# A change to a kernel

A Trainium2 kernel in raw Bass. Each change is traced through the code before it is run; then its result is given, and at the end why.

## The inputs

From the reference program:

~~~python
D_MODEL = 1024
BATCH = 1
SEQ = 512
DEPTH = 1
CHUNK = 64
SB_BLOCK = 128
SB_HEADS = 8
SB_HEAD_DIM = 64
SB_WIDTH = SB_HEADS * SB_HEAD_DIM
RET_HEADS = 8
RET_QK_DIM = 64
RET_V_DIM = 128
RET_QK_WIDTH = RET_HEADS * RET_QK_DIM
RET_V_WIDTH = RET_HEADS * RET_V_DIM
IN_COLS = 3 * SB_WIDTH + 2 * RET_QK_WIDTH + 2 * RET_V_WIDTH
N_BRANCHES = 2
ROPE_BASE = 10000.0
N_GROUPS = 4
EXPERTS_PER_GROUP = 4
N_EXPERTS = N_GROUPS * EXPERTS_PER_GROUP
TOP_K_IN_GROUP = 2
D_FF_EXPERT = 512
EPS = 1e-6
HEAD_DIM = 64
MIX_WIDTH = D_MODEL
N_HEADS_A = (MIX_WIDTH // 2) // HEAD_DIM
N_HEADS_B = (MIX_WIDTH // 2) // HEAD_DIM
D_NOPE = HEAD_DIM
D_ROPE = HEAD_DIM // 2
KV_RANK = 2 * HEAD_DIM
V_DIM = HEAD_DIM
IDX_HEADS = 8
IDX_DIM = HEAD_DIM
TOPK_MAX = 256
Q_BLOCK = 128
DILATED_PATTERNS = ((128, 1), (512, 4), (2048, 16))
CROSS_HEADS = 4
CROSS_HEAD_DIM = D_MODEL // CROSS_HEADS
MEM_TOKENS = 256
D_FF = 4 * D_MODEL
ROPE_THETA = 10000.0
NORM_EPS = 1e-6
_drawn_inputs = setup_inputs
def setup_inputs(seed=0):
    out = dict(first_inputs(seed))
    for name, value in second_inputs(seed + 1).items():
        if name != "x":
            out[name + "_2"] = value
    return out
def setup_inputs(seed=0):
    import zlib
    import numpy as np
    out = dict(_drawn_inputs(seed))
    spreads = {}
    factors = {'b_gate': 3.686,
     'ret_norm_g': 3.066,
     'b_group_router': 3.861,
     'b_expert_router': 4.508,
     'norm_mix_g_2': 3.004,
     'kv_norm_g_2': 8.0,
     'norm_cross_g_2': 8.0,
     'norm_mem_g_2': 8.0,
     'norm_mlp_g_2': 9.664,
     'norm_final_g_2': 7.425}
    for name, (base, spread) in spreads.items():
        noise = np.random.default_rng([zlib.crc32(name.encode()), seed]).standard_normal(out[name].shape)
        drawn = base * np.exp(spread * noise) if base else spread * noise
        out[name] = __import__('jax').numpy.asarray(drawn.astype(out[name].dtype))
    for name, factor in factors.items():
        out[name] = (out[name] * factor).astype(out[name].dtype)
    return out
~~~

## The kernel

This version passes the check below. Parts that the changes do not touch are left out, as marked.

~~~python
import numpy as np
import concourse.bass as bass
from concourse import mybir
F32 = mybir.dt.float32
FR = mybir.dt.float32r
I32 = mybir.dt.int32
U32 = mybir.dt.uint32
ACT = mybir.ActivationFunctionType
ALU = mybir.AluOpType
AX = mybir.AxisListType
P = 128
D = 1024
S = 512
KT = D // P
TB = S // P
HEADS = 8
HD = 64
RV = 128
NG, NE = 4, 16
NR = NG + NE
FF = 512
MEM = 256
# ... lines 23 to 34 left out
SEG = {512: 0, 384: 512, 128: 896, 256: 1024}
SPAN = 1280
COLS = {}
# ... lines 38 to 59 left out
def build(nc, d):
    BASE = 16512
    def at(name, kb, shape, dt=F32):
        return nc.alloc_sbuf_tensor_at(name, shape, dt, offset=BASE + int(kb * 1024))
    def sem(name):
        return nc.alloc_semaphore(name)
# ... lines 66 to 76 left out
    ones = at("ones", 129.5, [P, P])
    before = at("before", 130, [P, P])
# ... lines 79 to 83 left out
    def col(name, i=0):
        return cols[:, COLS[name] + i:COLS[name] + i + 1]
    psum = nc.alloc_psum_tensor("psum", [P, 8, 512], F32)
# ... lines 87 to 123 left out
    def dense_sync(sp, name, after=None):
# ... lines 125 to 132 left out
    def dense_pool(pool, name, after=None):
# ... lines 134 to 176 left out
        def __init__(self, done, first=0):
# ... lines 178 to 180 left out
    def dense_pe(pe, name, ah, al, n_tok=S, kts=KT, token_major=False, hooks=None,
                 norm=None):
        n, k = turns(name)
        c0, t0, per = FIRST_CHUNK[name], FIRST_TILE[name], per_chunk(name)
        def body(i):
            for b in range(k):
# ... lines 187 to 190 left out
                for m in range(per):
                    j = per * b + m
                    bank = (t0 + j) % 4
                    pe.wait_ge(bank_free, t0 + j + 1 + k * per * i)
                    for kt in range(kts):
                        if norm and j == 0:
                            norm.wait_split(pe, kt + 1)
# ... lines 198 to 201 left out
                        else:
                            mm = three_pass(pe, psum[:, bank, 0:n_tok], wh[:, m, kt, :], wl[:, m, kt, :],
                                            ah[:, kt, 0:n_tok], al[:, kt, 0:n_tok], kt == 0, kt == kts - 1)
# ... lines 205 to 207 left out
        if hooks:
            for i in range(n):
# ... lines 210 to 219 stand in the diff
            self.x, self.gain, self.n, self.hi, self.lo, self.out, self.bank = x, gain, n_tok, hi, lo, out, bank
            self.u, self.a, self.s = norms["sums"], norms["all"], KT * norms["split"]
            norms["sums"] += sums
            norms["all"] += not deferred
            norms["split"] += hi is not None
            w = n_tok * 4 / 1024
# ... lines 226 to 232 stand in the diff
                self.y = [at(f"{tag}_y{b}", y_kb + w * b, [P, n_tok]) for b in range(3)]
        def gain_of(self, kt):
            return col(self.gain, kt) if isinstance(self.gain, str) else self.gain[:, kt:kt + 1]
        def wait_scaled(self, eng, n):
            eng.wait_ge(n_scaled, KT * self.a + n)
        def wait_split(self, eng, n=KT):
            eng.wait_ge(n_low, self.s + n)
# ... lines 240 to 245 left out
        def act_sum(self, act, arrived, meanwhile=None, root=True):
            if root:
                self.warm_up(act)
            for kt in range(KT):
                arrived(act, kt)
                self.square(act, kt)
            if meanwhile:
                meanwhile()
# ... lines 254 to 279 stand in the diff
                a, b = self.sq
            else:
# ... lines 282 to 290 stand in the diff
            else:
                dve.wait_ge(n_inverted, self.u + 1)
            def low(kt):
                dve.wait_ge(n_high, self.s + kt + 1)
                dve.tensor_tensor(self.lo[:, kt, :], self.y[kt % 3][:, :], self.hi[:, kt, :].bitcast(F32),
                                  ALU.subtract).then_inc(n_low, 1)
            for kt in range(KT):
                if self.hi is not None and kt >= 3:
                    dve.wait_ge(n_low, self.s + kt - 2)
                y = self.y[kt % 3][:, :] if self.hi is not None else self.out[:, kt, :]
                dve.scalar_tensor_tensor(out=y, in0=self.x[:, kt, :], scalar=self.gain_of(kt), in1=self.rstd[:, :],
                                         op0=ALU.mult, op1=ALU.mult).then_inc(n_scaled, 1)
# ... lines 303 to 306 left out
        def high_gained(self, act, kt):
            act.activation(self.hi[:, kt, :], self.x[:, kt, :], ACT.Copy, scale=self.gain_of(kt)).then_inc(n_high, 1)
        def low_gained(self, dve, kt):
            dve.wait_ge(n_high, self.s + kt + 1)
            dve.scalar_tensor_tensor(out=self.lo[:, kt, :], in0=self.x[:, kt, :], scalar=self.gain_of(kt),
                                     in1=self.hi[:, kt, :].bitcast(F32), op0=ALU.mult, op1=ALU.subtract)\
               .then_inc(n_low, 1)
        def wait_inverted(self, eng):
            eng.wait_ge(n_inverted, self.u + 1)
        def pe(self, pe):
            pe.wait_ge(n_added, (KT - 1) * (self.u + 1))
            pe.matmul(psum[:, self.bank, 0:self.n], ones[:, :], self.sum[:, :], start=True, stop=True)\
              .then_inc(n_summed, 1)
    dve_step = sem("dve_step")
    steps = {"dve": 0}
    def link(dve, ins):
# ... lines 323 to 329 stand in the diff
            dve.wait_ge(tile_done, t0 + t + 1)
            dve.tensor_tensor(res[:, t, :], res[:, t, :], psum[:, (t0 + t) % 4, :], ALU.add).then_inc(bank_free, 1)
            if norm and t >= 1 and norm.hi is not None:
                norm.low_gained(dve, t - 1)
            if norm and t >= 2:
                norm.add_square(dve, t - 1)
        if norm:
# ... lines 337 to 344 stand in the diff
        for t in range(KT):
            if t % 2 == 1:
                split_hi(act, c0 + 2 + t // 2, t0 + t + 1)
            act.wait_ge(bank_free, t0 + t + 5)
            if gained:
                gained(t)
# ... lines 351 to 356 left out
    x_landed = [sem(f"x_landed{g}") for g in range(4)]
# ... lines 358 to 360 left out
    cols_landed = sem("cols_landed")
# ... lines 362 to 406 left out
    Z = [flat[:, 1536 * b:1536 * b + SPAN] for b in range(2)]
# ... lines 408 to 413 left out
    def sticks_tensor(pe):
        pe.wait_ge(bank_free, FIRST_TILE["gate_sb"] + 4)
        def scores(h):
            r = HD * (h % 2)
            if h >= 2:
                pe.wait_ge(w_done, h - 1)
            for j in range(TB):
                o, n = span(j)
                mm = pe.matmul(Z[h % 2][:, o:o + n], sb_k[r:r + HD, h // 2, j * P:(j + 1) * P],
                               sb_q[r:r + HD, h // 2, j * P:S], start=(j != 3), stop=True, skip_group_check=True)
            mm.then_inc(z_done, 1)
# ... lines 425 to 435 left out
        def values(h):
# ... lines 437 to 453 left out
    def sticks_vector(dve):
# ... lines 455 to 458 left out
        def low(p):
# ... lines 460 to 467 left out
    def sticks_scalar(act):
# ... lines 469 to 482 left out
        def high(p):
# ... lines 484 to 494 left out
    def sticks_gpsimd(pool):
        def mask(buf, done):
            for j in range(TB):
                o, _ = span(j)
                ins = pool.affine_select(out=buf[:, o:o + P], in_=buf[:, o:o + P], compare_op=ALU.is_gt, fill=0.0,
# ... lines 500 to 508 left out
    ret_q = at("ret_q", 144, [P, 4, S])
    ret_k = at("ret_k", 152, [P, 4, S])
# ... lines 511 to 575 left out
    def gate_scalar(act):
        dense_act(act, "gate_sb", lambda e, i, j, bank: e.activation(
            gate[:, bass.ds(4 * i + j, 1), :], psum[:, bank:bank + 1, :], ACT.Sigmoid,
            bias=cols[:, bass.ds(4 * i + j + COLS["bgate"], 1)]).then_inc(bank_free, 1))
# ... lines 580 to 584 left out
    def gate_vector(dve):
        def gated(e, i, j, bank):
            e.wait_ge(tile_done, FIRST_TILE["sb_out"] + j + 1)
            e.tensor_tensor(mix[:, j, :], psum[:, bank, :], gate[:, j, :], ALU.mult).then_inc(bank_free, 1)
        dve.wait_ge(bank_free, FIRST_TILE["sb_out"] + 4)
        dense_vector(dve, "sb_out", gated)
        rot1.vector(dve, "ret_q", 2)
        rot1.vector(dve, "ret_k", 2)
    def gate_tensor(pe):
        dense_pe(pe, "gate_sb", x_hi, x_lo)
        dense_pe(pe, "sb_out", y_hi, y_lo, kts=4, norm=Parts(y_low))
# ... lines 596 to 608 stand in the diff
        for h in range(2):
            sp.dma_start(dec[h][:, :], d["decay"][h]).then_inc(r_landed[h], 16)
    def retention_sync(sp):
        for h in range(2, HEADS):
            sp.wait_ge(rp_done, h - 1)
            sp.dma_start(dec[h % 2][:, :], d["decay"][h]).then_inc(r_landed[h % 2], 16)
# ... lines 615 to 687 stand in the diff
    g_mul, g_hi, g_lo, m_add, m_hi, m_lo = (
        sem("mix_" + n) for n in ("gated", "gated_high", "gated_low", "sum", "high", "low"))
    mem = at("mem", 176, [P, KT, MEM])
    mem_landed = sem("mem_landed")
    m_high = at("mem_hi", 96, [P, KT, MEM], FR)
    m_low = at("mem_lo", 104, [P, KT, MEM], FR)
    norm_mem = Norm("norm_mem", mem, "mem", 184, n_tok=MEM, hi=m_high, lo=m_low, bank=7, rstd_kb=140, y_kb=141)
    norm2 = Norm("norm2", res, "ffn", 184, deferred=True)
    hn = at("hn", 144, [P, KT, S])
    hn_ready = sem("hn_ready")
    names5 = ("ret_g", "gate_ret", "ret_out", "out")
    def mix_sync(sp):
        sp.wait_ge(rv_done, HEADS)
# ... lines 701 to 710 left out
    def mix_scalar(act):
        t0, c0 = FIRST_TILE["ret_g"], FIRST_CHUNK["ret_g"]
        norm_mem.act_sum(act, lambda e, kt: e.wait_ge(mem_landed, 16), root=False)
        def high(t):
# ... lines 715 to 727 left out
        dense_act(act, "gate_ret", lambda e, i, j, bank: e.activation(
            gate2[:, bass.ds(4 * i + j, 1), :], psum[:, bank:bank + 1, :], ACT.Sigmoid,
            bias=cols[:, bass.ds(4 * i + j + COLS["bgate"] + KT, 1)]).then_inc(bank_free, 1))
        norm_mem.act_root(act)
        t0, c0 = FIRST_TILE["ret_out"], FIRST_CHUNK["ret_out"]
        for t in range(KT):
            act.wait_ge(m_add, t + 1)
            act.activation(x_hi[:, t, :], mix[:, t, :], ACT.Copy).then_inc(m_hi, 1)
            if t % 2 == 1:
                split_hi(act, c0 + 2 + t // 2, t0 + t + 1)
        norm_mem.act_split(act)
        residual_act(act, "out", norm2, root=False, gained=lambda t: act.activation(
            hn[:, t, :], res[:, t, :], ACT.Copy, scale=col("ffn", t)).then_inc(hn_ready, 1))
# ... lines 741 to 747 stand in the diff
               .then_inc(g_lo, 1)
        for t in range(KT):
            dve.wait_ge(bank_free, t0 + t + 5)
            dve.tensor_tensor(g_tmp[t % 4][:, :], g_tmp[t % 4][:, :], ret_y[:, t, :], ALU.mult).then_inc(g_mul, 1)
# ... lines 752 to 758 stand in the diff
            dve.wait_ge(m_hi, t + 1)
            dve.tensor_tensor(x_lo[:, t, :], mix[:, t, :], x_hi[:, t, :].bitcast(F32), ALU.subtract).then_inc(m_lo, 1)
        for t in range(KT):
# ... lines 762 to 767 left out
            dve.tensor_tensor(mix[:, t, :], mix[:, t, :], m_tmp[t % 4][:, :], ALU.add).then_inc(m_add, 1)
            if t >= 1:
# ... lines 770 to 779 stand in the diff
        dense_pe(pe, "out", x_hi, x_lo, norm=Parts(m_lo))
    LISTS = NE * TB + 4
    hn_rows = nc.dram_tensor("hn_rows", [S, D], F32).ap()
    expert_rows = nc.dram_tensor("expert_rows", [2 * S + P, D], F32).ap()
# ... lines 784 to 789 left out
    hn_tok = [at(f"hn_tok{b}", 160 + 4 * b, [P, D]) for b in range(2)]
    w_router = at("w_router", 168, [P, KT, NR])
    _small = [170.0]
    def small(name, shape, dt=F32):
        t = at("r_" + name, _small[0], shape, dt)
        _small[0] += (int(np.prod(shape[1:])) * 4 + 31) // 32 * 32 / 1024
# ... lines 796 to 802 stand in the diff
        ("geq", [NG]), ("gord", [NG]), ("gtop", []), ("gone", [NG]), ("gpen", [NG])))
    ml, eeq, eord, etop = (small(n, [P, TB] + s) for n, s in (("masked", [NE]), ("eeq", [NE]), ("eord", [NE]), ("etop", [])))
    best = small("best", [P, 2, TB])
    eoh = small("eone", [P, 2, TB, NE])
    both = small("both", [P, TB, NE])
# ... lines 808 to 816 left out
    lgt_done, lgt_read = sem("route_logits_t"), sem("route_logits_t_read")
    r_in, lg_done, tr_done, tr_read, hn_stored, gdif_done, gexp_done, edif_done, eexp_done, both_done, rank_done, \
        hot_done, lists_done = (sem("route_" + n) for n in (
# ... lines 820 to 857 left out
    def route_tensor(pe):
# ... lines 859 to 865 left out
        def mean_squares():
            pe.wait_ge(n_added, (KT - 1) * (norm2.u + 1))
            for q in range(TB):
                mm = pe.matmul(psum[:, 6, 256 + q:257 + q], norm2.sum[:, q * P:(q + 1) * P], ones[:, 0:1],
                               start=(q == 0), stop=(q == TB - 1), skip_group_check=True)
# ... lines 871 to 877 stand in the diff
        def rows(q):
            for half in range(2):
# ... lines 880 to 909 left out
    def route_scalar(act):
        def rows(q):
            for half in range(2):
# ... lines 913 to 915 left out
                act.activation(hn_tok[q % 2][:, half * 512:(half + 1) * 512], psum[:, 4 + half, :], ACT.Copy,
                               scale=tok_rstd[:, q:q + 1]).then_inc(tr_read, 1)
            act.wait_ge(tr_read, 2 * (q + 1))
            act.dma_start(hn_rows[q * P:(q + 1) * P, :], hn_tok[q % 2][:, :])\
               .then_inc(hn_half[q] if q < 2 else hn_stored, 16)
# ... lines 921 to 928 stand in the diff
        dense_act(act, "k_mem", lambda e, i, j, bank: e.activation(
            kc_out[:, 4 * i + j, :], psum[:, bank, 0:MEM], ACT.Copy).then_inc(bank_free, 1),
            hooks={0: lambda: [rows(2), rows(3)]})
        act.wait_ge(gdif_done, 1)
        act.activation(gexp[:, :, :], gdif[:, :, :], ACT.Exp).then_inc(gexp_done, 1)
        act.wait_ge(edif_done, 1)
        act.activation(eexp[:, :], edif[:, :], ACT.Exp).then_inc(eexp_done, 1)
        dense_act(act, "v_mem", lambda e, i, j, bank: e.activation(
            vc_out[:, j % 2, 512 * i + 256 * (j // 2):512 * i + 256 * (j // 2) + 256], psum[:, bank, 0:256],
            ACT.Copy).then_inc(bank_free, 1), ahead=False)
        act.wait_ge(hn_stored, 32)
    def route_vector(dve):
        def first_best(values, top, eq, order, otop, one, nth, n):
            link(dve, dve.tensor_reduce(top, values, AX.X, ALU.max))
            link(dve, dve.tensor_tensor(eq[:, :, :], values, wide(top, [P, TB, n], 2), ALU.is_equal))
# ... lines 944 to 951 stand in the diff
        for q in range(TB):
            ins = dve.scalar_tensor_tensor(out=lg[:, q, :], in0=psum[:, 6, q * NR:(q + 1) * NR],
                                           scalar=tok_rstd[:, q:q + 1], in1=b_router[:, :], op0=ALU.mult, op1=ALU.add)
        link(dve, ins)
# ... lines 956 to 963 left out
        for q in range(TB):
            ins = dve.tensor_tensor(ml4[:, q], ml4[:, q], wide(gpen[:, q, :], [P, NG, 4], 2), ALU.add)
        link(dve, ins)
        first_best(ml[:, :, :], best[:, 0, :], eeq, eord, etop, eoh[:, 0], ranks[:, NG:NG + NE], NE)
        link(dve, dve.scalar_tensor_tensor(out=ml[:, :, :], in0=eoh[:, 0], scalar=-2 * BIG, in1=ml[:, :, :],
                                           op0=ALU.mult, op1=ALU.add))
# ... lines 970 to 975 left out
        for k in range(2):
            ins = dve.tensor_tensor(pick[:, k], psum[:, 6, 0:TB * NE].rearrange("p (q e) -> p q e", e=NE),
                                    eoh[:, k], ALU.mult)
        link(dve, ins)
        for k in range(2):
            ins = dve.tensor_reduce(rank[:, k, :], pick[:, k], AX.X, ALU.add)
# ... lines 982 to 987 left out
        link(dve, dve.scalar_tensor_tensor(out=slot[:, :, :], in0=w1[:, :, :], scalar=-float(P),
                                           in1=rank[:, :, :], op0=ALU.mult, op1=ALU.add))
# ... lines 990 to 994 left out
        for v in range(TB):
            ins = dve.tensor_tensor(list_hot[:, :, v, :], tagged[:, :, :, :].rearrange("p k q e -> p (k q) e"),
# ... lines 997 to 1077 left out
    y_stored = [sem(f"moe_y_stored{b}") for b in range(2)]
    tr = [sem(f"moe_x_transposed{b}") for b in range(2)]
    tr_high = sem("moe_x_high")
    tr_ev = [sem(f"moe_x_low{b}") for b in range(2)]
    moe_high, moe_low, moe_used, y_free, silu_done, h_ready, ht_done, ht_high, ht_read, yy_read, credits = (
        sem("moe_" + n) for n in ("high", "low", "used", "y_free", "silu", "hidden", "hidden_t", "hidden_t_high",
# ... lines 1084 to 1086 left out
    def expert_loop(eng, body):
        n_rounds = rounds_of(eng)
        with eng.Fori(0, n_rounds) as r:
            with eng.Fori(0, PAIRS) as i:
                body(r * PAIRS + i, i, r)
# ... lines 1092 to 1098 stand in the diff
        def _(sp):
            sp.wait_ge(kv_moved, 32)
# ... lines 1101 to 1303 left out
    yrow = [[at(f"yrow{k}{q}", 144 + 4 * (4 * k + q), [P, D]) for q in range(TB)] for k in range(2)]
    ysum = at("ysum", 176, [P, TB, D])
    yrows_landed = [sem(f"yrows_landed{q}") for q in range(TB)]
# ... lines 1307 to 1319 stand in the diff
        @block.sync
        def _(sp):
# ... lines 1322 to 1330 left out
        def _(dve):
# ... lines 1332 to 1349 left out
            add(7)
            dve.wait_ge(esum_sq, 2 * TB)
# ... lines 1352 to 1359 stand in the diff
                pool.wait_ge(yt_added, 2 * q + 2)
                if q >= 2:
                    pool.wait_ge(esq_done, 2 * (q - 1))
                pool.tensor_tensor(hg[q % 2][:, :, :], res[:, :, q * P:(q + 1) * P],
                                   wide(cols[:, COLS["end1"]:COLS["end1"] + KT], [P, KT, P], 2), ALU.mult)\
                    .then_inc(hg_done, 1)
# ... lines 1366 to 1368 left out
        def _(act):
            for q in range(TB):
                act.wait_ge(yt_added, 2 * q + 2)
                if q >= 1:
                    act.wait_ge(esum_sq, 2 * q - 1)
                act.activation(esq[0][:, :, :], res[:, :, q * P:(q + 1) * P], ACT.Square).then_inc(esq_done, 1)
                act.wait_ge(hg_done, q + 1)
                if q >= 1:
                    act.wait_ge(esum_sq, 2 * q)
                act.activation(esq[1][:, :, :], hg[q % 2][:, :, :], ACT.Square).then_inc(esq_done, 1)
                if q < RING:
# ... lines 1380 to 1387 stand in the diff
                for m in range(2):
                    pe.wait_ge(esq_done, 2 * q + m + 1)
                    for kt in range(KT):
                        mm = pe.matmul(psum[:, 5 + m, q * P:(q + 1) * P], ones[:, :], esq[m][:, kt, :],
                                       start=(kt == 0 and q == 0), stop=(kt == KT - 1), skip_group_check=True)
                    mm.then_inc(esum_sq, 1)
# ... lines 1394 to 1410 left out
    bias = at("kept_bias", 178, [P, SPAN])
# ... lines 1412 to 1415 left out
    top8 = at("top8", 207.25, [P, 8])
    q_i = at("q_idx", 80, [P, 4, S])
# ... lines 1418 to 1425 stand in the diff
    rot2 = Rotary("rot2", (96, 104), [("q_idx", 2, 8), ("q_rope", 1, 16), ("q_b", 2, 8), ("k_b", 2, 8)])
    kc_t = [at(f"keys_t{b}", 170 + 2 * b, [P, S]) for b in range(2)]
    proj_in, kv_steps, ct_done, ct_read, ql_done, \
        ql_read, li_done, li_relu, li_added, li_masked, x1_done, wi_read, wi_turned, wi_ready, k_rotated, k_moved = (
            sem("proj_" + n) for n in (
# ... lines 1431 to 1436 left out
    def project_sync(sp):
# ... lines 1438 to 1441 left out
        sp.dma_start(bias[:, o:o + P], d["causal"][:, o:o + P]).then_inc(proj_in, 16)
# ... lines 1443 to 1479 left out
    def project_scalar(act):
# ... lines 1481 to 1483 left out
        act.activation(kv_sq[:, :], psum[:, KEYS_T % 4, :], ACT.Square).then_inc(bank_free, 1)
        act.wait_ge(tile_done, KEYS_T + 2)
        act.activation(wi[96:96 + HEADS, :], psum[96:96 + HEADS, (KEYS_T + 1) % 4, :], ACT.Copy,
                       scale=HEADS ** -0.5 * HD ** -0.5).then_inc(wi_read, 1)
        split_hi(act, KEYS_C + 2, KEYS_T + 2)
# ... lines 1489 to 1495 stand in the diff
        def q_nope(e, i, j, bank):
            e.activation(q_a[0:HD, 2 * j, :], psum[0:HD, bank, :], ACT.Copy)
            e.activation(q_a[HD:P, 2 * j + 1, :], psum[HD:P, bank, :], ACT.Copy).then_inc(bank_free, 1)
# ... lines 1499 to 1506 left out
        act.activation(c_tok[:, :, :].rearrange("p q c -> p (q c)"), psum[:, 7, :], ACT.Copy).then_inc(ct_read, 1)
        for h in range(HEADS):
            r = HD * (h % 2)
            act.wait_ge(ql_done, h + 1)
            act.activation(k_a[r:r + HD, h, :], psum[r:r + HD, 4 + h % 4, :], ACT.Copy).then_inc(ql_read, 1)
        dense_act(act, "q_rope")
        act.wait_ge(k_moved, 32)
        for src, r, odd in ((k_both, HD, 0), (k_r, 0, 1)):
            for h in range(odd, HEADS, 2):
                ins = act.activation(k_a[r:r + 32, h, :], src[r:r + 32, :], ACT.Copy)
        ins.then_inc(ql_read, 1)
        for name in ("q_b", "k_b"):
            dense_act(act, name)
        dense_act(act, "v_b", lambda e, i, j, bank: e.activation(
            v_b[:, j % 4, 256 * (j // 4):256 * (j // 4) + 256], psum[:, bank, 0:256], ACT.Copy).then_inc(bank_free, 1))
    def project_vector(dve):
# ... lines 1523 to 1525 left out
        dve.wait_ge(tile_done, KEYS_T + 2)
        dve.wait_ge(wi_read, 1)
# ... lines 1528 to 1534 stand in the diff
        rot2.vector(dve, "q_idx", 2)
# ... lines 1536 to 1543 stand in the diff
        dve.wait_ge(wi_ready, 1)
        for u, (qt, h, o, n) in enumerate(INDEX):
            dve.wait_ge(li_relu, u + 1)
            if h == 0:
                dve.tensor_scalar(bias[:, o:o + n], relu[u % 2][:, 0:n], w_eff[:, qt, h:h + 1], None, ALU.mult)\
# ... lines 1549 to 1563 left out
        done = 0
        for upto, turn in turns8:
            for qt in rounds8[done:upto]:
                keep_eight(qt)
            done = upto
# ... lines 1569 to 1574 left out
    def project_tensor(pe):
# ... lines 1576 to 1589 left out
        pe.matmul(psum[:, 4, :], ones[:, :], kv_sq[:, :], start=True, stop=True).then_inc(kv_steps, 1)
        for q in range(TB):
            mm = pe.transpose(psum[:, 5, q * HEADS:(q + 1) * HEADS], wi[96:96 + HEADS, q * P:(q + 1) * P],
                              ident[96:96 + HEADS, 96:96 + HEADS])
        mm.then_inc(wi_turned, 1)
# ... lines 1595 to 1601 stand in the diff
            r = HD * (h % 2)
            if u >= 4:
# ... lines 1604 to 1608 left out
        pe.wait_ge(kv_steps, KV_NORMED)
# ... lines 1610 to 1640 left out
    def attend_tensor(pe):
        def scores(h):
            for qt in reversed(range(TB)):
                if h >= 2 and qt >= TB - 2:
                    pe.wait_ge(t_read, 2 * (h - 1) - (qt == TB - 1))
                n = P * (qt + 1)
                o = SEG[n]
                out, q = Z[h % 2][:, o:o + n], slice(qt * P, (qt + 1) * P)
                if h < HEADS:
                    lhs, rhs = q_a[:, h, q], k_a[:, h, 0:n]
                else:
                    r, g = HD * (h % 2), h % HEADS // 2
                    lhs, rhs = q_b[r:r + HD, g, q], k_b[r:r + HD, g, 0:n]
                mm = pe.matmul(out, lhs, rhs, start=(qt != 0), stop=True, skip_group_check=True)
            mm.then_inc(s_done, 1)
# ... lines 1656 to 1666 left out
        def values(h):
# ... lines 1668 to 1677 left out
            for j in range(TB):
# ... lines 1679 to 1682 left out
                mm = pe.matmul(out[:, S - n:S], lhs, prob_t[h % 2][:, o:o + n], start=(j == 0), stop=(j == TB - 1),
                               skip_group_check=True)
# ... lines 1685 to 1708 left out
    def attend_vector(dve):
        def low(p):
# ... lines 1711 to 1713 left out
        def softmax(h):
            b = h % 2
            scale = (HD + 32) ** -0.5 if h < HEADS else HD ** -0.5
# ... lines 1717 to 1723 left out
            for lo, hi, blocks in ((0, S, (3,)), (S, SPAN, (0, 1, 2))):
                link(dve, dve.tensor_tensor(score[b][:, lo:hi], Z[b][:, lo:hi], (bias if h < HEADS else dil_bias)[:, lo:hi],
                                            ALU.add))
                for qt in blocks:
                    n = P * (qt + 1)
                    ins = dve.tensor_reduce(smax[b][:, qt:qt + 1], score[b][:, SEG[n]:SEG[n] + n], AX.X, ALU.max)
# ... lines 1730 to 1732 left out
        def normalise(h):
# ... lines 1734 to 1737 left out
            for qt in range(2):
                n = P * (qt + 1)
                ins = dve.tensor_scalar(score[b][:, SEG[n]:SEG[n] + n], score[b][:, SEG[n]:SEG[n] + n],
# ... lines 1741 to 1752 left out
    def attend_scalar(act):
        def high(p):
            act.wait_ge(av_done, 2 * p + 2)
            act.activation(y_hi[:, p, :], psum[:, 7, :], ACT.Copy).then_inc(av_high, 1)
        def exp(h):
            b = h % 2
            scale = (HD + 32) ** -0.5 if h < HEADS else HD ** -0.5
            act.wait_ge(s_read, 2 * h + 1)
            for qt in reversed(range(TB)):
# ... lines 1762 to 1764 left out
                ins = act.activation(score[b][:, SEG[n]:SEG[n] + n], score[b][:, SEG[n]:SEG[n] + n], ACT.Exp,
                                     bias=snmax[b][:, qt:qt + 1], scale=scale, accum_out=ssum[b][:, qt:qt + 1])
# ... lines 1767 to 1827 left out
    def cross_stage_scalar(act):
        residual_act(act, "out2", norm_cross, root=False, gained=lambda t: norm_cross.high_gained(act, t))
        dense_act(act, "q_cross", hooks={0: lambda: norm_cross.act_root(act)})
        def exp(h):
            act.wait_ge(cs_max, h + 1)
            for q in range(TB):
                ins = act.activation(cs[h % 2][:, q, :], flat[:, 1024 * (h % 2) + 256 * q:1024 * (h % 2) + 256 * (q + 1)],
# ... lines 1835 to 1843 left out
        def high(t):
# ... lines 1845 to 1854 left out
    def cross_stage_vector(dve):
        def scaled(e, i, j, bank):
# ... lines 1857 to 1874 left out
        def low(t):
# ... lines 1876 to 1889 left out
    def cross_stage_tensor(pe):
# ... lines 1891 to 1894 left out
        def scores(h):
            b = h % 2
            if h >= 2:
                pe.wait_ge(cs_exp, h - 1)
            for q in range(TB):
                for half in range(2):
                    mm = pe.matmul(flat[:, 1024 * b + 256 * q:1024 * b + 256 * (q + 1)],
                                   qc[:, 2 * h + half, q * P:(q + 1) * P], kc[:, 2 * h + half, :],
                                   start=(half == 0 and q % 2 == 0), stop=(half == 1), skip_group_check=True)
            mm.then_inc(cs_done, 1)
# ... lines 1905 to 1912 left out
        def values(h):
# ... lines 1914 to 1966 left out
    def mlp_vector(dve):
        def low(g, t):
# ... lines 1969 to 2047 left out
def _layout(v):
# ... lines 2049 to 2115 left out
    small = np.concatenate([a["w_group_router"][0], a["w_expert_router"][0]], axis=1)
# ... lines 2117 to 2150 left out
~~~

## The check

Each version is built for the chip and then run in the instruction-level simulator with its race detector on. The run must end, and the outputs must be finite and agree with the reference within bounds. A version can fail by a data race, a semaphore race, a deadlock, NaN or inf, wrong values, a read of memory that it has not written, or a refusal by the build. The simulator fills memory that was never written with NaN and refuses most reads of bytes that still belong to an earlier tile.

## Change 1, to the kernel above

~~~diff
--- before.py
+++ after.py
@@ -210,10 +210,13 @@
                 body(i)
         else:
             loop(pe, n, body)
-    warm = at("warm", 207.5, [P, 1])
-    n_squared, n_added, n_summed, n_rooted, n_inverted, n_scaled, n_high, n_low = (
-        sem("norm_" + x) for x in ("squared", "added", "summed", "rooted", "inverted", "scaled", "high", "low"))
+    n_squared, n_added, n_summed, n_logged, n_inverted, n_scaled, n_high, n_low = (
+        sem("norm_" + x) for x in ("squared", "added", "summed", "logged", "inverted", "scaled", "high", "low"))
     norms = {"sums": 0, "all": 0, "split": 0}
+    def inverse_root(act, out, log, mean, scale, logged, n, done):
+        act.activation(log, mean, ACT.Ln, scale=scale, bias=col("eps")).then_inc(logged, 1)
+        act.wait_ge(logged, n + 1)
+        act.activation(out, log, ACT.Exp, scale=-0.5).then_inc(done, 1)
     class Norm:
         def __init__(self, tag, x, gain, temps_kb, n_tok=S, hi=None, lo=None, out=None, bank=0,
                      rstd_kb=None, y_kb=None, sums=True, deferred=False):
@@ -226,7 +229,7 @@
             if sums:
                 self.sq = [at(f"{tag}_sq{b}", temps_kb + w * b, [P, n_tok]) for b in range(2)]
                 self.sum = at(f"{tag}_sum", temps_kb + 2 * w, [P, n_tok])
-                self.rms = at(f"{tag}_rms", temps_kb + 3 * w, [P, n_tok])
+                self.log = at(f"{tag}_log", temps_kb + 3 * w, [P, n_tok])
                 self.rstd = at(f"{tag}_rstd", temps_kb + 4 * w if rstd_kb is None else rstd_kb, [P, n_tok])
             if hi is not None and not deferred:
                 y_kb = temps_kb + 5 * w if y_kb is None else y_kb
@@ -254,26 +257,24 @@
             if root:
                 self.act_root(act)
         def warm_up(self, act):
-            act.activation(warm[:, :], col("eps"), ACT.Sqrt)
+            act.preload_act_table_set("natural_log_exp_and_others")
         def square(self, act, kt):
             if kt >= 2:
                 act.wait_ge(n_added, (KT - 1) * self.u + kt - 1)
             act.activation(self.sq[kt % 2][:, :], self.x[:, kt, :], ACT.Square).then_inc(n_squared, 1)
         def act_root(self, act):
             act.wait_ge(n_summed, self.u + 1)
-            act.activation(self.rms[:, :], psum[:, self.bank, 0:self.n], ACT.Sqrt, scale=1.0 / D, bias=col("eps"))\
-               .then_inc(n_rooted, 1)
+            inverse_root(act, self.rstd[:, :], self.log[:, :], psum[:, self.bank, 0:self.n], 1.0 / D, n_logged, self.u,
+                         n_inverted)
         def act_split(self, act):
             if self.hi is not None:
                 for kt in range(KT):
                     act.wait_ge(n_scaled, KT * self.a + kt + 1)
                     act.activation(self.hi[:, kt, :], self.y[kt % 3][:, :], ACT.Copy).then_inc(n_high, 1)
-        def vector_sum(self, dve, arrived, invert=True):
+        def vector_sum(self, dve, arrived):
             arrived(dve, KT - 1)
             for kt in range(1, KT):
                 self.add_square(dve, kt)
-            if invert:
-                self.vector_invert(dve)
         def add_square(self, dve, kt):
             dve.wait_ge(n_squared, KT * self.u + kt + 1)
             if kt == 1:
@@ -282,9 +283,6 @@
                 a, b = self.sum, self.sq[kt % 2]
                 dve.wait_ge(n_added, (KT - 1) * self.u + kt - 1)
             dve.tensor_tensor(self.sum[:, :], a[:, :], b[:, :], ALU.add).then_inc(n_added, 1)
-        def vector_invert(self, dve):
-            dve.wait_ge(n_rooted, self.u + 1)
-            dve.reciprocal(self.rstd[:, :], self.rms[:, :]).then_inc(n_inverted, 1)
         def vector_split(self, dve, ready=None):
             if ready:
                 ready()
@@ -323,7 +321,7 @@
         steps["dve"] += 1
         ins.then_inc(dve_step, 1)
         dve.wait_ge(dve_step, steps["dve"])
-    def add_residual(dve, name, norm=None, invert=True):
+    def add_residual(dve, name, norm=None):
         t0 = FIRST_TILE[name]
         dve.wait_ge(bank_free, t0 + 4)
         for t in range(KT):
@@ -337,8 +335,6 @@
             if norm.hi is not None:
                 norm.low_gained(dve, KT - 1)
             norm.add_square(dve, KT - 1)
-            if invert:
-                norm.vector_invert(dve)
     def residual_act(act, name, norm, root=True, gained=None):
         c0, t0 = FIRST_CHUNK[name], FIRST_TILE[name]
         norm.warm_up(act)
@@ -596,13 +592,14 @@
         dense_pe(pe, "ret_q", x_hi, x_lo)
         dense_pe(pe, "ret_k", x_hi, x_lo)
         dense_pe(pe, "ret_v", x_hi, x_lo, token_major=True)
-    prod = [at(f"ret_prod{b}", 176 + 5 * b, [P, SPAN]) for b in range(2)]
+    prod = [at(f"ret_prod{b}", kb, [P, SPAN]) for b, kb in enumerate((176, 181, 104, 139))]
     dec = [at(f"decay{b}", 186 + 2 * b, [P, S]) for b in range(2)]
     ret_y = at("ret_y", 80, [P, KT, S])
-    rq = [[at(f"ret_{n}{b}", 96 + 2 * k + 8 * b, [P, S]) for b in range(2)] for k, n in enumerate(("sq", "rms", "rstd"))]
+    ret_sq, ret_rstd = ([at(f"ret_{n}{b}", 96 + 2 * k + 4 * b, [P, S]) for b in range(2)]
+                        for k, n in enumerate(("sq", "rstd")))
     r_landed = [sem(f"decay_landed{b}") for b in range(2)]
-    rs_done, rp_done, rv_done, rc_done, rsq_done, rm_done, rr_done, ri_done, ry_done = (
-        sem("ret_" + n) for n in ("scores", "decayed", "values", "copied", "squared", "summed", "rooted", "inverted",
+    rs_done, rp_done, rv_done, rc_done, rsq_done, rm_done, rl_done, ri_done, ry_done = (
+        sem("ret_" + n) for n in ("scores", "decayed", "values", "copied", "squared", "summed", "logged", "inverted",
                                   "normed"))
     def retention_first_decays(sp):
         sp.wait_ge(y_done, HEADS)
@@ -615,73 +612,75 @@
     def retention_tensor(pe):
         rot1.wait(pe, "ret_k", 1)
         pe.wait_ge(bank_free, FIRST_TILE["ret_g"] + 4)
-        def scores(h):
-            r = HD * (h % 2)
-            if h >= 2:
-                pe.wait_ge(rp_done, h - 1)
+        def scores(p):
+            if p >= 1:
+                pe.wait_ge(rp_done, 2 * p)
             for j in range(TB):
                 o, n = span(j)
-                mm = pe.matmul(Z[h % 2][:, o:o + n], ret_k[r:r + HD, h // 2, j * P:(j + 1) * P],
-                               ret_q[r:r + HD, h // 2, j * P:S], start=(j != 3), stop=True, skip_group_check=True)
+                for h in (2 * p, 2 * p + 1):
+                    r = HD * (h % 2)
+                    mm = pe.matmul(Z[h % 2][:, o:o + n], ret_k[r:r + HD, p, j * P:(j + 1) * P],
+                                   ret_q[r:r + HD, p, j * P:S], start=(j != 3), stop=True, skip_group_check=True)
             mm.then_inc(rs_done, 1)
         def values(h):
             pe.wait_ge(rp_done, h + 1)
             if h >= 2:
-                pe.wait_ge(rr_done, h - 1)
+                pe.wait_ge(rl_done, h - 1)
             for j in range(TB):
                 o, n = span(j)
                 mm = pe.matmul(psum[:, 6 + h % 2, S - n:S], ret_v[:, j, h * RV:(h + 1) * RV],
-                               prod[h % 2][:, o:o + n], start=(j == 0), stop=(j == TB - 1), skip_group_check=True)
+                               prod[h % 4][:, o:o + n], start=(j == 0), stop=(j == TB - 1), skip_group_check=True)
             mm.then_inc(rv_done, 1)
         def mean_square(h):
             pe.wait_ge(rsq_done, h + 1)
-            pe.matmul(psum[:, 6 + h % 2, :], ones[:, :], rq[0][h % 2][:, :], start=True, stop=True)\
+            pe.matmul(psum[:, 6 + h % 2, :], ones[:, :], ret_sq[h % 2][:, :], start=True, stop=True)\
               .then_inc(rm_done, 1)
         scores(0)
         for h in range(HEADS):
-            if h + 1 < HEADS:
-                scores(h + 1)
+            if h % 2 == 0 and h + 2 < HEADS:
+                scores(h // 2 + 1)
             values(h)
             if h >= 1:
                 mean_square(h - 1)
         mean_square(HEADS - 1)
     def retention_vector(dve):
         def decayed(h):
-            dve.wait_ge(rs_done, h + 1)
+            dve.wait_ge(rs_done, h // 2 + 1)
             dve.wait_ge(r_landed[h % 2], 16 * (h // 2 + 1))
-            if h >= 2:
-                dve.wait_ge(rv_done, h - 1)
+            if h >= 4:
+                dve.wait_ge(rv_done, h - 3)
             for j in range(TB):
                 o, n = span(j)
-                ins = dve.tensor_tensor(prod[h % 2][:, o:o + n], Z[h % 2][:, o:o + n], dec[h % 2][:, 0:n], ALU.mult)
+                ins = dve.tensor_tensor(prod[h % 4][:, o:o + n], Z[h % 2][:, o:o + n], dec[h % 2][:, 0:n], ALU.mult)
             ins.then_inc(rp_done, 1)
         def norm(h):
-            dve.wait_ge(rr_done, h + 1)
-            dve.reciprocal(rq[2][h % 2][:, :], rq[1][h % 2][:, :]).then_inc(ri_done, 1)
             dve.wait_ge(ri_done, h + 1)
             dve.scalar_tensor_tensor(out=ret_y[:, h, :], in0=ret_y[:, h, :], scalar=col("ret", h),
-                                     in1=rq[2][h % 2][:, :], op0=ALU.mult, op1=ALU.mult).then_inc(ry_done, 1)
+                                     in1=ret_rstd[h % 2][:, :], op0=ALU.mult, op1=ALU.mult).then_inc(ry_done, 1)
+        decayed(0)
+        decayed(1)
         for h in range(HEADS):
-            decayed(h)
-            if h >= 2:
-                norm(h - 2)
-        norm(HEADS - 2)
+            if h + 2 < HEADS:
+                decayed(h + 2)
+            if h >= 1:
+                norm(h - 1)
         norm(HEADS - 1)
     def retention_scalar(act):
+        act.preload_act_table_set("natural_log_exp_and_others")
         for h in range(HEADS + 1):
             if h < HEADS:
                 act.wait_ge(rv_done, h + 1)
-                act.activation(ret_y[:, h, :], psum[:, 6 + h % 2, :], ACT.Copy).then_inc(rc_done, 1)
                 if h >= 2:
                     act.wait_ge(rm_done, h - 1)
-                act.activation(rq[0][h % 2][:, :], psum[:, 6 + h % 2, :], ACT.Square).then_inc(rsq_done, 1)
+                act.activation(ret_sq[h % 2][:, :], psum[:, 6 + h % 2, :], ACT.Square).then_inc(rsq_done, 1)
+                act.activation(ret_y[:, h, :], psum[:, 6 + h % 2, :], ACT.Copy).then_inc(rc_done, 1)
             if h >= 1:
                 g = h - 1
                 act.wait_ge(rm_done, g + 1)
                 if g >= 2:
-                    act.wait_ge(ri_done, g - 1)
-                act.activation(rq[1][g % 2][:, :], psum[:, 6 + g % 2, :], ACT.Sqrt, scale=1.0 / RV, bias=col("eps"))\
-                   .then_inc(rr_done, 1)
+                    act.wait_ge(ry_done, g - 1)
+                inverse_root(act, ret_rstd[g % 2][:, :], ret_rstd[g % 2][:, :], psum[:, 6 + g % 2, :], 1.0 / RV, rl_done, g,
+                             ri_done)
     g_tmp = [at(f"g_tmp{b}", 144 + 2 * b, [P, S]) for b in range(4)]
     gate2 = at("gate2", 160, [P, KT, S])
     m_tmp = [at(f"m_tmp{b}", 152 + 2 * b, [P, S]) for b in range(4)]
@@ -741,7 +740,7 @@
     def mix_vector(dve):
         dve.wait_ge(ry_done, HEADS)
         t0 = FIRST_TILE["ret_g"]
-        norm_mem.vector_sum(dve, lambda e, kt: None, invert=False)
+        norm_mem.vector_sum(dve, lambda e, kt: None)
         def gated_low(t):
             dve.wait_ge(g_hi, t + 1)
             dve.tensor_tensor(y_lo[:, t, :], g_tmp[t % 4][:, :], y_hi[:, t, :].bitcast(F32), ALU.subtract)\
@@ -752,7 +751,6 @@
             if t >= 1:
                 gated_low(t - 1)
         gated_low(KT - 1)
-        norm_mem.vector_invert(dve)
         t0 = FIRST_TILE["ret_out"]
         dve.wait_ge(bank_free, t0 + 4)
         def mix_low(t):
@@ -770,10 +768,10 @@
                 mix_low(t - 1)
         mix_low(KT - 1)
         norm_mem.vector_split(dve)
-        add_residual(dve, "out", norm2, invert=False)
+        add_residual(dve, "out", norm2)
     def mix_tensor(pe):
         dense_pe(pe, "ret_g", x_hi, x_lo)
-        pe.wait_ge(rr_done, HEADS)
+        pe.wait_ge(rl_done, HEADS)
         norm_mem.pe(pe)
         dense_pe(pe, "gate_ret", x_hi, x_lo)
         dense_pe(pe, "ret_out", y_hi, y_lo, norm=Parts(g_lo))
@@ -796,7 +794,7 @@
         return t
     b_router, ranks, firsts, dest = (small(n, [P, w]) for n, w in (("bias", NR), ("ranks", NR), ("firsts", P + TB),
                                                                    ("dest", 2 * TB)))
-    tok_rms, tok_rstd = small("rms", [P, TB]), small("rstd", [P, TB])
+    tok_log, tok_rstd = small("log", [P, TB]), small("rstd", [P, TB])
     lg, gmax, gdif, gexp, gsum, pg = (small(n, [P, TB] + s) for n, s in (
         ("logits", [NR]), ("gmax", []), ("gdif", [NG]), ("gexp", [NG]), ("gsum", []), ("pgroup", [])))
     geq, gord, gtop, goh, gpen = (small(n, [P, TB] + s) for n, s in (
@@ -871,7 +869,7 @@
             mm.then_inc(n_summed, 1)
         def logits_by_token():
             pe.wait_ge(lgt_read, 1)
-            pe.wait_ge(n_rooted, norm2.u + 1)
+            pe.wait_ge(n_logged, norm2.u + 1)
             for q in range(TB):
                 mm = pe.transpose(psum[:, 6, q * NR:(q + 1) * NR], lg_t[0:NR, q * P:(q + 1) * P], ident[0:NR, 0:NR])
             mm.then_inc(lg_done, 1)
@@ -921,8 +919,7 @@
         act.wait_ge(lgt_done, 1)
         act.activation(lg_t[0:NR, :], psum[0:NR, 7, :], ACT.Copy).then_inc(lgt_read, 1)
         act.wait_ge(n_summed, norm2.u + 1)
-        act.activation(tok_rms[:, :], psum[:, 6, 256:256 + TB], ACT.Sqrt, scale=1.0 / D, bias=col("eps"))\
-           .then_inc(n_rooted, 1)
+        inverse_root(act, tok_rstd[:, :], tok_log[:, :], psum[:, 6, 256:256 + TB], 1.0 / D, n_logged, norm2.u, n_inverted)
         norm2.wait_inverted(act)
         rows(0)
         rows(1)
@@ -944,8 +941,6 @@
             link(dve, dve.tensor_tensor(order[:, :, :], eq[:, :, :], wide(nth, [P, TB, n], 1), ALU.mult))
             link(dve, dve.tensor_reduce(otop[:, :], order[:, :, :], AX.X, ALU.max))
             link(dve, dve.tensor_tensor(one, order[:, :, :], wide(otop[:, :], [P, TB, n], 2), ALU.is_equal))
-        dve.wait_ge(n_rooted, norm2.u + 1)
-        dve.reciprocal(tok_rstd[:, :], tok_rms[:, :]).then_inc(n_inverted, 1)
         norm2.wait_inverted(dve)
         dve.wait_ge(lg_done, 1)
         dve.wait_ge(r_in, 96)
@@ -1092,7 +1087,7 @@
         return n_rounds
     nc.clear_and_free_semaphores([
         z_done, log1p_steps, l_done, lm_done, c_done, w_done, wm_done, y_done, y_high, y_low,
-        rs_done, rp_done, rv_done, rc_done, rsq_done, rm_done, rr_done, ri_done, ry_done,
+        rs_done, rp_done, rv_done, rc_done, rsq_done, rm_done, rl_done, ri_done, ry_done,
         g_mul, g_hi, g_lo, m_add, m_hi, m_lo, *r_landed, *x_landed])
     with nc.Block() as block:
         @block.sync
@@ -1307,13 +1302,13 @@
     ys1, ys2, yt_done, yt_added = (sem("moe_sum_" + n) for n in ("first", "both", "transposed", "added"))
     hg = [at(f"h_gained{b}", 192 + 4 * b, [P, KT, P]) for b in range(2)]
     esq = [at(f"end_sq{b}", 48 + 4 * b, [P, KT, P]) for b in range(2)]
-    r12_inv, esum = (at(f"end_{n}", 56 + 2 * i, [P, S]) for i, n in enumerate(("rms12", "mean")))
-    erms = at("end_rms1", 204, [P, S])
+    log12, esum = (at(f"end_{n}", 56 + 2 * i, [P, S]) for i, n in enumerate(("log12", "mean")))
+    log1 = at("end_log1", 204, [P, S])
     r1 = at("end_rstd1", 140, [P, S])
     r12 = at("end_rstd12", 142, [P, S])
     g12 = at("end_gain12", 206, [P, KT])
-    hg_done, esq_done, esum_sq, esum_done, eroot = (
-        sem("end_" + n) for n in ("gained", "squared", "squares_summed", "mean", "rooted"))
+    hg_done, esq_done, esum_sq, esum_done, elog, einverted = (
+        sem("end_" + n) for n in ("gained", "squared", "squares_summed", "mean", "logged", "inverted"))
     norm3 = Norm("norm3", res, g12, 154, hi=x_hi, lo=x_lo, y_kb=164, sums=False)
     norm3.rstd = r12
     with nc.Block() as block:
@@ -1352,8 +1347,6 @@
             link(dve, dve.tensor_scalar(esum[:, :], psum[:, 5, :], EPS / D, EPS * EPS, ALU.mult, ALU.add))
             dve.scalar_tensor_tensor(out=esum[:, :], in0=psum[:, 6, :], scalar=1.0 / D, in1=esum[:, :],
                                      op0=ALU.mult, op1=ALU.add).then_inc(esum_done, 1)
-            dve.wait_ge(eroot, 1)
-            link(dve, dve.reciprocal(r12[:, :], r12_inv[:, :]))
         @block.gpsimd
         def _(pool):
             for q in range(TB):
@@ -1380,8 +1373,10 @@
                     split_hi(act, FIRST_CHUNK["keys"] + q, FIRST_TILE["keys"])
             norm3.warm_up(act)
             act.wait_ge(esum_done, 1)
-            act.activation(r12_inv[:, :], esum[:, :], ACT.Sqrt).then_inc(eroot, 1)
-            act.activation(erms[:, :], psum[:, 5, :], ACT.Sqrt, scale=1.0 / D, bias=col("eps")).then_inc(eroot, 1)
+            act.activation(log12[:, :], esum[:, :], ACT.Ln).then_inc(elog, 1)
+            act.wait_ge(elog, 1)
+            act.activation(r12[:, :], log12[:, :], ACT.Exp, scale=-0.5).then_inc(einverted, 1)
+            inverse_root(act, r1[:, :], log1[:, :], psum[:, 5, :], 1.0 / D, elog, 1, einverted)
         @block.tensor
         def _(pe):
             def sums(q):
@@ -1418,8 +1413,8 @@
     k_i = at("k_idx", 88, [P, S])
     w_uk = at("w_uk", 92, [P, HEADS, HD])
     relu = [at(f"relu{b}", 140 + 2 * b, [P, S]) for b in range(2)]
-    KV_SUMMED, KV_ROOTED, KV_INVERTED, KV_NORMED = 1, 2, 3, 4
-    kv_sq, kv_rms, kv_rstd = (at(f"kv_{n}", 183 + 2 * i, [P, S]) for i, n in enumerate(("sq", "rms", "rstd")))
+    KV_SUMMED, KV_LOGGED, KV_INVERTED, KV_NORMED = 1, 2, 3, 4
+    kv_sq, kv_log, kv_rstd = (at(f"kv_{n}", 183 + 2 * i, [P, S]) for i, n in enumerate(("sq", "log", "rstd")))
     k_both = at("k_both", 189, [P, S])
     wi = at("wi", 197, [P, S])
     cos_k, sin_k = at("cos_k", 199, [P, S]), at("sin_k", 201, [P, S])
@@ -1489,7 +1484,7 @@
         split_hi(act, KEYS_C + 3, KEYS_T + 3)
         dense_act(act, "q_idx")
         act.wait_ge(kv_steps, KV_SUMMED)
-        act.activation(kv_rms[:, :], psum[:, 4, :], ACT.Sqrt, scale=1.0 / P, bias=col("eps")).then_inc(kv_steps, 1)
+        inverse_root(act, kv_rstd[:, :], kv_log[:, :], psum[:, 4, :], 1.0 / P, kv_steps, KV_LOGGED - 1, kv_steps)
         act.wait_ge(wi_turned, 1)
         act.activation(w_eff[:, :, :].rearrange("p q h -> p (q h)"), psum[:, 5, 0:TB * HEADS], ACT.Copy)\
            .then_inc(wi_ready, 1)
@@ -1528,7 +1523,6 @@
         dve.tensor_tensor(kc_t[0][:, :], psum[:, (KEYS_T + 1) % 4, :], cos_k[:, :], ALU.mult).then_inc(bank_free, 1)
         dve.wait_ge(tile_done, KEYS_T + 3)
         dve.tensor_tensor(kc_t[1][:, :], psum[:, (KEYS_T + 2) % 4, :], sin_k[:, :], ALU.mult).then_inc(bank_free, 1)
-        link(dve, dve.reciprocal(r1[:, :], erms[:, :]))
         for kt in range(KT // 2):
             dve.scalar_tensor_tensor(out=res[:, kt, :], in0=res[:, kt, :], scalar=col("end1", kt), in1=r1[:, :],
                                      op0=ALU.mult, op1=ALU.mult).then_inc(x1_done, 1)
@@ -1536,8 +1530,6 @@
         for kt in range(KT // 2, KT):
             dve.scalar_tensor_tensor(out=res[:, kt, :], in0=res[:, kt, :], scalar=col("end1", kt), in1=r1[:, :],
                                      op0=ALU.mult, op1=ALU.mult).then_inc(x1_done, 1)
-        dve.wait_ge(kv_steps, KV_ROOTED)
-        dve.reciprocal(kv_rstd[:, :], kv_rms[:, :]).then_inc(kv_steps, 1)
         dve.wait_ge(kv_steps, KV_INVERTED)
         dve.scalar_tensor_tensor(out=c_kv[:, :], in0=c_kv[:, :], scalar=col("kv"), in1=kv_rstd[:, :],
                                  op0=ALU.mult, op1=ALU.mult).then_inc(kv_steps, 1)
@@ -1595,7 +1587,7 @@
         dense_pe(pe, "q_nope", x_hi, x_lo)
         rot2.wait(pe, "q_idx", 1)
         pe.wait_ge(k_moved, 32)
-        pe.wait_ge(kv_steps, KV_ROOTED)
+        pe.wait_ge(kv_steps, KV_LOGGED)
         pe.wait_ge(wi_ready, 1)
         pe.wait_ge(x1_done, KT)
         for u, (qt, h, o, n) in enumerate(INDEX):
~~~

### Trace

1. Hunks in order.
 - Norm setup: `warm` goes, `n_rooted` becomes `n_logged`, and `inverse_root` (Ln, wait, Exp) is added.
 - Norm buffers and methods: `rms` becomes `log` at the same offset; `warm_up` preloads a table; `act_root` writes `rstd`; `vector_invert` goes.
 - `add_residual`: loses `invert`.
 - Retention buffers: `prod` grows to four (176, 181, 104, 139 KB); `ret_sq` at 96, 100; `ret_rstd` at 98, 102; `rr_done` becomes `rl_done`.
 - Retention engines: scores in head pairs, `prod[h % 4]`, decays two ahead, Square before Copy on ScalarE, in-place Ln/Exp.
 - Mix and route: inversion moves to ScalarE; `tok_log`; waits renamed.
 - Semaphore list: renamed.
 - End block: `log12`, `log1`, `elog`, `einverted`; the VectorE reciprocal of `r12` goes.
 - Project: `kv_log`, `KV_LOGGED`; reciprocals of `r1` and `kv_rstd` go.

2. Norm counts. For norm u, Ln raises `n_logged` to u+1, `act.wait_ge(logged, n + 1)` passes, and Exp reads a completed log. Exp then raises `n_inverted` to u+1. `vector_split` keeps `dve.wait_ge(n_inverted, self.u + 1)`, so removing the reciprocal loses no order there. The maths is exp(-0.5 ln(m/D + eps)), which is the inverse root. Ln and Exp share `natural_log_exp_and_others`, as the Trainium skill's ScalarE page says, and both operands are fp32. Whether any left-out line still names `warm` cannot be seen.

3. Retention space. `ret_sq` covers 96-98 and 100-102, and `ret_rstd` covers 98-100 and 102-104. Each `prod` is 1280*4 = 5120 bytes: 176-181, 181-186, 104-109, 139-144. The decays start at 186 and `ret_q` at 144, and `ones` and `before` end at 130.5, so the printed tiles do not overlap. `norm_mem.rstd` at 140 overlaps `prod[3]`. Its Exp follows a sum whose matmul stands behind all of retention's matmuls on TensorE, so `prod[3]` has been read. Left-out tiles at 104 and 139 cannot be judged.

4. Pair scores. `scores(0)` fills Z[0] and Z[1] and raises `rs_done` to 1. `decayed(0)` and `decayed(1)` wait for 0//2+1 = 1 and 1//2+1 = 1. `scores(1)` waits `rp_done` >= 2, so both Z buffers have been read. `scores(3)` is issued at h=4 and waits for 6, met by `decayed(5)`, which VectorE issues in trip 3 before `norm(2)`. Z[0] starts at column 0 and Z[1] at 1536, so they hold banks 0-2 and 3-5. The two row groups of a pair (r = 0 and 64) therefore never write one bank together.

5. Product ring and deadlock. `decayed(4)` rewrites prod[0] and waits `rv_done` >= 1, i.e. `values(0)`. `decayed(7)` waits for 4, i.e. `values(3)`. VectorE trip 1 runs `decayed(3)` then `norm(0)`; the latter needs `mean_square(0)`, which TensorE issues after `values(1)`, needing only `rp_done` 2. The last trip's `norm(7)` needs `mean_square(7)` and Exp(7); ScalarE's trip 8 issues it. No cycle forms.

6. In-place `ret_rstd`. Ln(g) rewrites slot g%2 after `act.wait_ge(ry_done, g - 1)`, i.e. after `norm(g-2)` has read it. Exp follows its own wait on `rl_done`, and `norm(g)` waits `ri_done` >= g+1. This closes. `ret_sq[h % 2]` is rewritten after `rm_done` >= h-1, i.e. after `mean_square(h-2)`.

7. Swapped reads of banks 6 and 7. ScalarE now issues `act.activation(ret_sq[h % 2]...` with `rsq_done`, and only then `act.activation(ret_y[:, h, :], psum[:, 6 + h % 2, :], ACT.Copy).then_inc(rc_done, 1)`. TensorE overwrites that same bank in `mean_square`, whose only wait is `pe.wait_ge(rsq_done, h + 1)`. Before the change Copy stood in front of Square on ScalarE's strict FIFO queue. Does something else now order Copy(h) before `mean_square(h)`?

8. Middle trip, h=3. TensorE issues `values(4)` before `mean_square(3)`, and `values(4)` waits `rl_done` >= 3. That count comes from Ln(2), issued in ScalarE trip 3 after Copy(3). Copy(3) is thus covered for this trip.

9. First trip, h=0. `values(1)` is issued before `mean_square(0)`, but `if h >= 2` skips its `rl_done` wait. Its `rp_done` wait concerns VectorE only. `mean_square(0)` then waits `rsq_done` >= 1, which Square(0) supplies before Copy(0) has read bank 6. The matmuls of `values(1)` may take long enough to hide it in time, but no semaphore orders Copy(0) with the write.

10. Last trip, h=7. `values(7)` waits `rl_done` >= 6, which comes from Ln(5) in trip 6 and covers only Copy(6). `mean_square(6)` needs `rsq_done` 7. The closing `mean_square(7)` needs only `rsq_done` 8. Square(7) completes, TensorE is released and writes all of bank 7, while Copy(7) is the next ScalarE instruction and still reads bank 7. No later head's `values` stands between them on TensorE, so the overlap is real on this schedule. `rc_done` has no wait in the retention bodies, which are printed whole in the diff. The Trainium skill's PSUM page gives a TensorE write beside a ScalarE read of one bank and quadrant as a collision, with wrong data for the reader. `ret_y` for head 7 could also take sums of squares instead of values.

11. Route. `inverse_root(... n_logged, norm2.u, n_inverted)` raises both counts to `norm2.u + 1`; `logits_by_token` waits that `n_logged`, so bank 6 columns 256-259 have been read before the transposes. VectorE waits `n_inverted`. Closed.

12. End block. `elog` goes to 1, then `inverse_root` with n=1 raises it to 2 and waits for 2. `einverted` is never awaited in printed lines, and `r1` is read in `project_vector`. The old `erms` was likewise read there with no printed wait on its second `eroot` increment. Whether a block boundary or a left-out wait orders `r1` and `r12` is not printed, so this stays a lesser doubt.

13. Project. `kv_steps` stands at 1; Ln makes it 2, the wait for `KV_LOGGED` = 2 passes, and Exp makes it 3 = `KV_INVERTED`. The scale step waits for 3. TensorE's wait for `KV_LOGGED` covers the bank 4 read. Closed.

14. Weighing. The finding is the Square/Copy swap: heads 0 and 7 leave the Copy out of PSUM unordered with the mean-square matmul into the same bank. It exists on every schedule and retention comes early. Wrong head values would only follow from it, and the `r1`/`r12` doubt comes later. The forecast is a data race on PSUM bank 6 or 7 in retention.

Verdict before the run: it fails with a data race (chance of passing: 4 in 100).

### Result

The version failed with a data race.

~~~text
PsumBankConflict: PSUM bank conflict (core 0): PE WRITE(psum) and the earlier Activation READ(psum) both use PSUM bank 6, partitions 0-31, and nothing orders them: the earlier instruction is Activation instruction #118 and engine PE is only synchronized with Activation instructions through #117.
Prior Instruction I-1217 : ACT Activation out=[dt.float32@ret_y_104_set:[[4096, 128], [1, 512]]] in=[dt.float32@psum_set+3072:[[4096, 128], [1, 512]], 0, 1, 0] func=ActivationFunctionType.Copy  update:S[ret_copied]++1
Current Instruction I-3414 :  PE Matmult wait:S[ret_squared]>=1 out=[dt.float32@psum_set+3072:[[4096, 128], [1, 512]]] in=[dt.float32@ret_sq0_105_set:[[512, 128], [1, 512]], dt.float32@ones_63_set:[[128, 128], [1, 128]]] start_tensor_calc=True stop_tensor_calc=True tile_size=(128, 128) tile_position=(0, 0)  update:S[ret_summed]++1
~~~

## Trying a fix

Step 9 found it: Activation #118 is `Copy(0)`, reading bank 6 (element 3072 = 6*512). The PE write is `mean_square(0)`, whose `ret_squared` >= 1 covers only `Square(0)`, #117. The same wait leaves step 10's head 7 exposed; one edit covers every head.

~~~diff
--- before.py
+++ after.py
@@ -634,4 +634,5 @@
         def mean_square(h):
             pe.wait_ge(rsq_done, h + 1)
+            pe.wait_ge(rc_done, h + 1)
             pe.matmul(psum[:, 6 + h % 2, :], ones[:, :], ret_sq[h % 2][:, :], start=True, stop=True)\
               .then_inc(rm_done, 1)
~~~

`rc_done` rises once per head, so h + 1 means that `Copy(h)` has read its bank before `mean_square(h)` overwrites it. No wait stands between Square and Copy on ScalarE, so no deadlock cycle arises, and the swapped order stays. The risk is a second fault behind the first: `prod[2]` at 104, `prod[3]` at 139, or the earlier-written `r1` may meet a tile in left-out lines. The printed orders close, so passing is likely. Chance of passing: 87 in 100.

The patched version passed the check.

The run confirms that ordering each Copy before its head's mean-square matmul clears the check; the patched version was not run on a chip. The patch cures the fault and keeps the swapped order. It adds an order only for heads 0 and 7: for heads 1 to 6 the `rl_done` wait of `values(h + 1)` already stood behind `Copy(h)`. Since Square stands in front of Copy on one queue, the `rsq_done` wait is now redundant by the checker's count (not run without it). In the cause, "covers only" is too narrow: the wait covers Activation through #117. The forecast's remark on left-out tiles was a guess.

## Why change 1 failed

The deciding rule is that no two engines may use one PSUM bank and quadrant unordered; it comes from both the message and the Trainium skill's PSUM page. Before the change Copy stood in front of Square on ScalarE's strict FIFO queue, so `rsq_done` covered both reads.

If the two overlap on a chip, the reader mostly gets wrong data; without overlap in time a late Copy would take sums of squares. At head 0 TensorE still has `values(1)` in front of `mean_square(0)`; at head 7 no later head's `values` stands in front of `mean_square(7)`. Neither pair was run on a chip.

The trace in hindsight. The forecast was right, by the right cause: step 7 found the swap, step 9 the exact pair reported, and step 8 rightly cleared the middle trip. Step 10's pair on head 7 is not named by the message, and its "the overlap is real" was not shown by the run; the patched version orders the pair by the same wait. Step 5 is false in placing `norm(7)` in VectorE's last trip: it stands after the loop, which changes nothing in the outcome.

Step 3 is false in "the printed tiles do not overlap": besides the `norm_mem` rstd it then names, its y tiles at 141 to 144 KB overlap `prod[3]`, `mem_lo` at 104 overlaps `prod[2]`, `mem_hi` at 96 overlaps the `ret_sq` and `ret_rstd` tiles, and `mem` at 176 overlaps `prod[0]` and `prod[1]`, among other pairs. The patched version keeps these and the simulator accepts them. Steps 2, 3 and 12 leaned on left-out lines: the pass settles, for the checker, the `warm` name, the unseen tiles and the `r1`/`r12` ordering.

To carry over. When two reads of one buffer or PSUM bank on one engine's queue are swapped, check that some wait in front of another engine's next write there counts, directly or through a further engine that has waited for it, the later read, or a compute instruction or a drain behind it on that queue. Do so for the first and last trips too, where a ring's other waits may be skipped or may not reach.
